# A change to a kernel

A Trainium2 kernel in raw Bass. Each change is traced through the code before it is run; then its result is given, and at the end why.

## The inputs

From the reference program:

~~~python
D_MODEL = 1024
BATCH = 1
SEQ = 512
DEPTH = 1
CHUNK = 64
PLE_DIM = 256
POOL_WIDTH = D_MODEL // 4
POOL_GROUPS = 4
POOL_GROUP_DIM = POOL_WIDTH // POOL_GROUPS
POOL_WINDOWS = (2, 4, 8, 16)
ATTN_HEAD_DIM = 64
ATTN_HEADS = (3 * D_MODEL // 8) // ATTN_HEAD_DIM
ATTN_WIDTH = ATTN_HEADS * ATTN_HEAD_DIM
N_PREV_CHUNKS = 8
BAND_CHUNKS = N_PREV_CHUNKS + 1
REL_CLIP = 128
SSM_WIDTH = D_MODEL - POOL_WIDTH - ATTN_WIDTH
SSM_GROUP_DIM = 16
SSM_GROUPS = SSM_WIDTH // SSM_GROUP_DIM
SSM_STATE = 64
MIX_WIDTH = POOL_WIDTH + ATTN_WIDTH + SSM_WIDTH
IN_PROJ_WIDTH = POOL_WIDTH + 3 * ATTN_WIDTH + SSM_WIDTH
N_EXPERTS = 16
N_EXPERT_GROUPS = 4
EXPERTS_PER_GROUP = N_EXPERTS // N_EXPERT_GROUPS
TOP_K = 2
D_EXPERT = D_MODEL // 4
DN_ALPHA = (2 * DEPTH) ** 0.25
DN_BETA = (8 * DEPTH) ** -0.25
NORM_EPS = 1e-5
kernel_name = 'hybrid_pool_chunkattn_s5_grouped_moe'
~~~

The reference program's inputs, by name, type and shape:

~~~text
x: float32 [1, 512, 1024]
p: float32 [1, 1, 512, 256]
w_in: float32 [1, 1024, 1792]
w_out: float32 [1, 1024, 1024]
w_pool: float32 [1, 4, 64, 64]
pool_scale: float32 [1, 256]
rel_bias: float32 [1, 6, 257]
ssm_a_re: float32 [1, 24, 64]
ssm_a_im: float32 [1, 24, 64]
ssm_log_dt: float32 [1, 24]
ssm_b_re: float32 [1, 24, 64, 16]
ssm_b_im: float32 [1, 24, 64, 16]
ssm_c_re: float32 [1, 24, 16, 64]
ssm_c_im: float32 [1, 24, 16, 64]
ssm_d: float32 [1, 384]
w_glu: float32 [1, 384, 384]
b_glu: float32 [1, 384]
g_pool: float32 [1, 256]
g_attn: float32 [1, 384]
g_ssm: float32 [1, 384]
ln1_g: float32 [1, 1024]
ln1_b: float32 [1, 1024]
ln2_g: float32 [1, 1024]
ln2_b: float32 [1, 1024]
w_router: float32 [1024, 16]
router_bias: float32 [16]
w_exp_gate: float32 [1, 16, 1024, 256]
w_exp_up: float32 [1, 16, 1024, 256]
w_exp_down: float32 [1, 16, 256, 1024]
w_ple_gate: float32 [1, 1024, 1024]
w_ple_proj: float32 [1, 256, 1024]
~~~

## The kernel

This version passes the check below. Parts that the changes do not touch are left out, as marked.

~~~python
from contextlib import ExitStack
import numpy as np
import concourse.bass as bass
from concourse import mybir
F32 = mybir.dt.float32
F32R = mybir.dt.float32r
I32 = mybir.dt.int32
ALU = mybir.AluOpType
ACT = mybir.ActivationFunctionType
AX = mybir.AxisListType
P = 128
D = 1024
T = 512
NT = T // P
KD = D // P
POOL_W, ATT_W, SSM_W = 256, 384, 384
# ... lines 17 to 33 left out
LATE = 2
# ... lines 35 to 75 left out
def trunk(nc, io, out):
    with ExitStack() as ctx:
# ... lines 78 to 82 left out
        RA = sb("region_a", [P, 14336])
        RB = sb("region_b", [P, 8192])
        RC = sb("region_c", [P, 9600])
        RE = sb("region_e", [P, 4096])
        RF = sb("region_f", [P, 4096])
        RG = sb("region_g", [P, 4096])
        RH = sb("region_h", [P, 7680])
# ... lines 90 to 97 left out
        ln_mv = sb("ln_mv", [P, NT, 2])
        ln_rs = sb("ln_rs", [P, NT, 2])
# ... lines 100 to 104 left out
        w_ssm = RA[:, O_SSM:O_SSM + KD * 384].rearrange("p (k n) -> p k n", k=KD)
        w_q = RA[:, O_Q:O_Q + KD * 384].rearrange("p (k n) -> p k n", k=KD)
        w_k = RA[:, O_K:O_K + KD * 384].rearrange("p (k n) -> p k n", k=KD)
        w_v = RA[:, O_V:O_V + KD * 384].rearrange("p (k n) -> p k n", k=KD)
        w_up = RA[:, O_PL:O_PL + KD * 256].rearrange("p (k n) -> p k n", k=KD)
        prob = RA[:, 0:7680].rearrange("p (r n) -> p r n", r=HEADS)
        w_glu = RA[:, 12288:13440].rearrange("p (k n) -> p k n", k=3)
# ... lines 112 to 131 left out
        xT = RE[:, :].rearrange("p (k t) -> p k t", k=KD)
        hdT = RE[:, :].rearrange("p (k t) -> p k t", k=KD)
        hg = RE[:, :].rearrange("p (r n) -> p r n", r=4)
# ... lines 135 to 137 left out
        xh = RF[:, :].rearrange("p (t d) -> p t d", t=NT)
# ... lines 139 to 141 left out
        probT = [home.rearrange("p (r n) -> p r n", r=2) for home in (RG[:, 0:2560], RA[:, 0:2560], RA[:, 2560:5120])]
# ... lines 143 to 159 left out
        lng2 = RH[:, 5120:6144]
        lnb2 = RH[:, 6144:7168]
        ple_t = RH[:, 5120:6144]
        rtT = RH[:, 6144:6144 + T]
        sq2 = RA[:, 9216:10240].rearrange("p (r n) -> p r n", r=2)
        ebuf = [RA[:, 0:6144], RB[:, 0:6144], RA[:, 6144:12288], RC[:, 0:6144]]
# ... lines 166 to 172 left out
        pg_hi = over("ple_gate_upper", KD * D, A0 + 4 * 6144)
        pg_lo = over("ple_gate_lower", KD * D, C0)
        H_AT = (A0 + 4 * 4096, R0, R0 + 4 * 2048, B0 + 4 * 6144)
        h_hi = [over(f"hidden_upper{t}", D, H_AT[t]) for t in range(NT)]
        h_lo = [over(f"hidden_lower{t}", D, H_AT[t] + 4 * D) for t in range(NT)]
# ... lines 178 to 181 left out
        gelu_lo = over("gelu_lower", 3 * T, H0 + 4 * 1536)
        dn_hi_last = over("down_upper_last", 2048, A0)
        dn_lo = [over(f"down_lower{b}", 2 * D, E0[b] + 4 * 4096) for b in range(4)]
        gu_hi = over("gate_up_upper", KS * 2 * DE, H0)
        x_hi = [over(f"tokens_upper{r}", KS * P, G0 + 4 * (1024 * r + (KD - KS) * P)) for r in range(2)]
        x_lo = over("tokens_lower", KS * P, H0 + 4 * 4096)
        act_hi = [over(f"act_upper{r}", DE, C0 + 4 * (6144 + 768 * r + 512)) for r in range(2)]
        act_lo = [over(f"act_lower{r}", DE, C0 + 4 * (7680 + DE * r)) for r in range(2)]
        bank = [ctx.enter_context(nc.psum_tensor(f"bank{i}", [P, 512], F32)) for i in range(8)]
        def dram(name, shape, dt=F32):
            return nc.dram_tensor(name, shape, dt, kind="Internal").ap()
        u_d = dram("u_scratch", (CH, SSM_W, NC))
        y_d = dram("y_scratch", (CH, SSM_W, NC))
        h_d = dram("h_scratch", (T, D))
        inv_d = dram("slot_scratch", (SLOT_TILES * P, 2), I32)
        zero_d = dram("zero_scratch", (P, D))
        ye_d = dram("expert_scratch", (2 * T, D))
        dt_, expo, ang, turns, angr, sinf, sinh = (
            sm[:, lo:lo + w] for lo, w in ((0, 36), (36, 48), (84, 48), (132, 48), (180, 48), (228, 48), (276, 48)))
        u8 = sm[:, 324:348].rearrange("p (r q) -> p r q", r=2)
        mag8 = sm[:, 348:360]
        r_s = rt[:, 0:NT * NE]
        r_sel = rt[:, 1024:1024 + (NT + 1) * NE].rearrange("p (t e) -> p t e", t=NT + 1)
        eps_t = sb("eps_t", [P, 1])
        io_t = sb("io_t", [P, 2 * NT], I32)
        pad_t = sb("pad_t", [P, 2 * SLOT_TILES], I32)
        slot_i = sb("slot_i", [P, 2 * NT], I32)
        pair_w = RH[:, 4864:4864 + 4 * NT].rearrange("p (t k o) -> p t k o", k=2, o=2)
        pair_i = RH[:, 4864:4864 + 4 * NT].bitcast(I32).rearrange("p (t o) -> p t o", o=2)
        inv_w = RH[:, 4896:4896 + 2 * SLOT_TILES].rearrange("p (e o) -> p e o", o=2)
        inv_i = RH[:, 4896:4896 + 2 * SLOT_TILES].bitcast(I32).rearrange("p (e o) -> p e o", o=2)
        tok_t = RH[:, 4960:4960 + SLOT_TILES].bitcast(I32)
# ... lines 214 to 219 stand in the diff
        yl_lo = [over(f"late_lower{i}", D, B0 + 4 * ((2 * i + 1) * D)) for i in range(LATE)]
        cur_t = sb("cur_t", [P, 2], I32)
        over_i = sb("over_i", [1, 8], I32)
        e_off = sb("e_off", [P, NE])
        io_o = sb("io_o", [P, OVER])
        wgt = sb("wgt", [P, 2, NT])
        S = {n: sem(n) for n in (
            "x_in0 x_in1 x_in2 x_in3 wqk_in wv_in wup_in small_in par_in rb_in gp_in wglu_in rc_in "
            "wo_in wpg_in wpp_in ln_in xh_in "
            "const_set dve_step act_step gp_step uT_done qk_done pool_in_done v_done rates_in bx_ready bxT_done "
            "kern_in kern_done rot_ready xrot_done "
            "u_out u_back m0_in s_ready s_moved y_evac y_out y_back yin_ready gelu_done glu_lo_set glu_sig ssm_done "
            "pool_ready pool_mixed pe_u pe_qk pe_pool pe_v pe_bxT pe_kern pe_x pe_s pe_pt pe_pv pe_pm pe_y "
            "pe_glu s_read s_max p_exp p_norm pt_evac pv_evac sq_done sq_added pe_sq rms_sqrt x_scaled wo_read pe_wo "
            "ang trig rt_by_token sel_ready gu_hi_set gu_lo_set z_ready ln_sqrt h_ready pe_hT hT_evac h_out0 h_out1 h_out2 h_out3 pe_rt sig_rt pe_cnt slots_ready inv_put "
            "inv_back tok_ready ye_zero ple_hi_set ple_lo_set pe_pg pe_pp ple_sig ple_done "
# ... lines 236 to 242 stand in the diff
        eu_v = io["w_exp_up"].rearrange("e (p k) n -> e p (k n)", k=KD)
        ed_v = io["w_exp_down"].rearrange("e (p k) n -> e p (k n)", k=2)
        @block.sync
        def _(sp):
            def load(dst, src, signal):
                sp.dma_start(dst, src).then_inc(S[signal], 16)
            xv = io["xT"].rearrange("(p k) t -> p k t", k=KD)
            for i in range(4):
                ks = slice(FIRST_K[i], FIRST_K[i + 1])
                load(xT[:, ks, :], xv[:, ks, :], f"x_in{i}")
                load(w_ssm[:, ks, :], w_in_v[:, ks, POOL_W + 3 * ATT_W:IN_W], f"x_in{i}")
            load(par[:, C_BRE:SSM_COLS], io["ssm_par"][:, C_BRE:SSM_COLS], "par_in")
            load(w_q, w_in_v[:, :, POOL_W:POOL_W + ATT_W], "wqk_in")
            load(w_k, w_in_v[:, :, POOL_W + ATT_W:POOL_W + 2 * ATT_W], "wqk_in")
            load(w_up, w_in_v[:, :, 0:POOL_W], "wup_in")
            load(rbias, io["rel_tab"], "rb_in")
            load(w_v, w_in_v[:, :, POOL_W + 2 * ATT_W:POOL_W + 3 * ATT_W], "wv_in")
            sp.wait_ge(S["const_set"], 1)
            sp.dma_start(zero_d, RH[:, 3072:3072 + D]).then_inc(S["ye_zero"], 16)
            sp.wait_ge(S["ye_zero"], 16)
            sp.wait_ge(S["kern_done"], 2)
            for i in range(2):
                for j in range(CH):
                    sp.dma_start(m0_of(i)[GD * j:GD * (j + 1), :, j:CH, :], kern[32 * i:32 * i + GD, :, 0:CH - j, :]).then_inc(S["m0_in"], 16)
            sp.wait_ge(S["pe_x"], 1)
            load(rcnt, io["rcnt"], "rc_in")
            sp.wait_ge(S["s_ready"], 1)
            sv = s_in.rearrange("p (q r) c -> p q r c", r=2)
            for r in range(2):
                for par_ in range(2):
                    sp.dma_start(sv[64 * r:64 * r + 64, :, par_, :],
                                 x_tmp[64 * par_:64 * par_ + 64, r, :].rearrange("p (q c) -> p q c", q=Q)).then_inc(S["s_moved"], 16)
# ... lines 275 to 286 left out
            load(xh, io["x"].rearrange("(t p) d -> p t d", p=P), "xh_in")
# ... lines 288 to 300 left out
            sp.wait_ge(S["sq_added"], 5)
            def load_expert(b, e, first=False):
                sp.dma_start(ebuf[b][:, 0:2048], eg_v[e]).then_inc(S[f"e_in{b}"], 16)
                sp.dma_start(ebuf[b][:, 2048:4096], eu_v[e]).then_inc(S[f"e_in{b}"], 16)
                sp.dma_start(ebuf[b][:, 4096:6144], ed_v[e]).then_inc(S[f"e_in{b}"], 16)
            sp.dma_start(ebuf[0][:, 0:2048], eg_v[0]).then_inc(S["e_in0"], 16)
            sp.dma_start(ebuf[0][:, 2048:4096], eu_v[0]).then_inc(S["e_in0"], 16)
            for c in range(2 * NT):
                sp.dma_start(ye_d[c * P:(c + 1) * P, :], zero_d).then_inc(S["ye_zero"], 16)
            for t in range(NT):
                sp.wait_ge(S["h_ready"], t + 1)
                sp.dma_start(h_d[t * P:(t + 1) * P, :], xh[:, t, :]).then_inc(S[f"h_out{t}"], 16)
            sp.wait_ge(S["pe_wo"], 2 * NT)
            load_expert(1, 1)
            sp.wait_ge(S["pe_pg"], 2)
            sp.dma_start(ebuf[0][:, 4096:6144], ed_v[0]).then_inc(S["e_in0"], 16)
            sp.wait_ge(S["pe_pg"], 2 * NT)
            load_expert(2, 2)
            load_expert(3, 3)
            sp.wait_ge(S["ple_done"], 2 * NT)
            load(lng2, io["ln"][2:3, :].partition_broadcast(P), "ln2_in")
            load(lnb2, io["ln"][3:4, :].partition_broadcast(P), "ln2_in")
            for e in range(NE - 4):
                sp.wait_ge(S["pe_gu"], e + 1)
                sp.dma_start(ebuf[e % 4][:, 0:2048], eg_v[e + 4]).then_inc(S[f"e_in{e % 4}"], 16)
                sp.dma_start(ebuf[e % 4][:, 2048:4096], eu_v[e + 4]).then_inc(S[f"e_in{e % 4}"], 16)
                if e >= 1:
                    sp.wait_ge(S["pe_dn"], e)
                    sp.dma_start(ebuf[(e - 1) % 4][:, 4096:6144], ed_v[e + 3]).then_inc(S[f"e_in{(e - 1) % 4}"], 16)
            sp.wait_ge(S["pe_dn"], NE - 4)
            sp.dma_start(ebuf[3][:, 4096:6144], ed_v[NE - 1]).then_inc(S["e_in3"], 16)
            yv = ye_d.rearrange("(t p k) d -> t k p d", p=P, k=2)
# ... lines 333 to 339 stand in the diff
            sp.wait_ge(S["pe_dn"], NE + 1)
            with sp.If(n_over > 0):
                with sp.Fori(0, OVER) as o:
                    with sp.If(o < n_over):
                        e = sp.value_load(over_i[0:1, bass.ds(o + 1, 1)], min_val=0, max_val=NE - 1)
                        sp.wait_ge(S["o_col"], o + 1)
                        sp.dma_start(ebuf[0][:, 0:2048], eg_v[bass.ds(e, 1)].rearrange("o p n -> p (o n)")).then_inc(S["o_in"], 16)
                        sp.dma_start(ebuf[0][:, 2048:4096], eu_v[bass.ds(e, 1)].rearrange("o p n -> p (o n)")).then_inc(S["o_in"], 16)
                        sp.dma_start(ebuf[0][:, 4096:6144], ed_v[bass.ds(e, 1)].rearrange("o p n -> p (o n)")).then_inc(S["o_in"], 16)
                        sp.wait_ge(S["o_out"], 16 * (o + 1))
                        sp.sem_inc(S["o_round"], 1)
            for i, t in enumerate((0, 1, 2, 3)):
                sp.wait_ge(S["o_dve"], i + 1)
                sp.dma_start(out[t * P:(t + 1) * P, :], xh[:, t, :]).then_inc(S["out_st"], 16)
            sp.wait_ge(S["out_st"], 16 * NT)
        @block.gpsimd
        def _(gp):
            n = [0]
            def link(ins):
                n[0] += 1
                ins.then_inc(S["gp_step"], 1)
                gp.wait_ge(S["gp_step"], n[0])
            g = nc.gpsimd
            link(g.memset(ident[:], 0.0))
            link(g.memset(ones[:], 1.0))
            link(g.affine_select(out=ident[:], in_=ident[:], compare_op=ALU.not_equal, fill=1.0, base=0,
                                 pattern=[[-1, P]], channel_multiplier=1))
            link(g.affine_select(out=tri[:], in_=ones[:], compare_op=ALU.is_gt, fill=0.0, base=0,
                                 pattern=[[1, P]], channel_multiplier=-1))
            link(g.memset(w_pl[:], 0.0))
            link(g.tensor_tensor(fold[:], ident[:, 0:NE], ident[:, 32:32 + NE], ALU.add))
            link(g.tensor_tensor(fold[:], fold[:], ident[:, 64:64 + NE], ALU.add))
# ... lines 372 to 437 left out
            def scale_x(t):
                g.tensor_scalar(xh[:, t, :], xh[:, t, :], ALPHA, None, ALU.mult).then_inc(S["x_scaled"], 1)
# ... lines 440 to 450 left out
            for i in range(NT):
                for k in range(2):
                    gp.indirect_dma_start(
                        out=inv_d, out_offset=bass.IndirectOffsetOnAxis(ap=slot_i[:, 2 * i + k:2 * i + k + 1], axis=0),
                        in_=pair_i[:, 2 * i + k, :], in_offset=None,
                        bounds_check=SLOT_TILES * P - 1, oob_is_err=False).then_inc(S["inv_put"], 16)
            gp.wait_ge(S["inv_put"], 16 * (2 * NT + 1))
            gp.dma_start(inv_i, inv_d.rearrange("(c p) o -> p c o", p=P), allow_slow_non_contiguous=True).then_inc(S["inv_back"], 16)
            def gather(dst, idx, signal):
                gp.indirect_dma_start(out=dst, out_offset=None, in_=h_d,
                                      in_offset=bass.IndirectOffsetOnAxis(ap=idx, axis=0),
                                      bounds_check=T - 1, oob_is_err=False).then_inc(S[signal], 16)
            def scatter(idx, src, signal):
                gp.indirect_dma_start(out=ye_d, out_offset=bass.IndirectOffsetOnAxis(ap=idx, axis=0),
                                      in_=src, in_offset=None,
                                      bounds_check=2 * T - 1, oob_is_err=False).then_inc(S[signal], 16)
            gp.wait_ge(S["tok_ready"], 1)
            for t in range(NT):
                gp.wait_ge(S[f"h_out{t}"], 16)
            gp.wait_ge(S["ye_zero"], 16 * (2 * NT + 1))
            for e in range(4):
                gp.wait_ge(S["pe_pg"], 4 if e < 2 else 6)
                gather(hg[:, e, :], tok_t[:, e:e + 1], f"hg_in{e}")
            for e in range(NE):
                if e + 4 < NE:
                    gp.wait_ge(S["pe_hgT"], e + 1)
                    gather(hg[:, e % 4, :], tok_t[:, e + 4:e + 5], f"hg_in{e % 4}")
                if e < NE - LATE:
                    gp.wait_ge(S["ye_evac"], 2 * e + 2)
                    scatter(inv_i[:, e, 0:1], y_e[e % 4], f"ye_out{e % 4}")
            n_over = gp.value_load(over_i[0:1, 0:1], min_val=0, max_val=OVER)
            for b in range(4):
# ... lines 483 to 494 stand in the diff
                with gp.Fori(0, OVER) as o:
                    with gp.If(o < n_over):
                        gp.wait_ge(S["o_col"], o + 1)
                        gp.sem_inc(S["o_round"], 1)
                        gather(hg[:, 0, :], cur_t[:, 0:1], "o_hg")
                        gp.wait_ge(S["o_ye"], 2 * o + 2)
                        gp.sem_inc(S["o_round"], 1)
                        scatter(cur_t[:, 1:2], y_e[0], "o_out")
                        gp.wait_ge(S["o_out"], 16 * (o + 1))
                        gp.sem_inc(S["o_round"], 1)
                for k in range(2):
                    for t in range(NT):
                        gp.dma_start(xh[:, t, :], yv[t, k], accum_op=ALU.add).then_inc(S["o_acc"], 16)
                    gp.wait_ge(S["o_acc"], 16 * NT * (3 + k))
        @block.scalar
        def _(ac):
            a = nc.scalar
            n = [0]
            def link(ins):
                n[0] += 1
                ins.then_inc(S["act_step"], 1)
                ac.wait_ge(S["act_step"], n[0])
            ac.dma_start(par[:, 0:C_BRE], io["ssm_par"][:, 0:C_BRE]).then_inc(S["rates_in"], 16)
            ac.dma_start(vec[:], io["vec"]).then_inc(S["small_in"], 16)
            ac.dma_start(w_rt[:], io["w_router"].rearrange("(p k) n -> p k n", k=KD)).then_inc(S["small_in"], 16)
            def gain(m):
                return vec[:, V_GAIN + m:V_GAIN + m + 1]
            ac.wait_ge(S["rates_in"], 16)
            link(a.activation(dt_[:], par[:, C_LDT:C_LDT + NG], ACT.Exp))
            ac.wait_ge(S["ang"], 1)
            link(a.activation(expo[:], expo[:], ACT.Exp))
            link(a.activation(sinf[:], angr[:], ACT.Sin))
            a.activation(sinh[:], angr[:], ACT.Sin, scale=0.5).then_inc(S["trig"], 1)
            ac.wait_ge(S["small_in"], 32)
            for m in range(2):
                link(a.activation(ps_gain[:, m:m + 1], vec[:, V_PS + m:V_PS + m + 1], ACT.Copy, scale=gain(m)))
            ac.wait_ge(S["par_in"], 16)
            link(a.activation(par[64:P, C_CA:C_CB], par[64:P, C_CA:C_CB], ACT.Copy, scale=-1.0))
            link(a.activation(par[:, C_CB:SSM_COLS], par[:, C_CB:SSM_COLS], ACT.Copy, scale=-1.0))
# ... lines 534 to 562 left out
            def exps(h):
                ac.wait_ge(S["s_max"], h + 1)
                for i in range(NT):
                    o, w = PROB_AT[i], (i + 1) * P
                    blk = prob[:, h, o:o + w]
                    last = a.activation(blk, blk, ACT.Exp, bias=att_mx[:, h, i:i + 1],
# ... lines 569 to 590 left out
            def pv_copy(pair, dst):
                ac.wait_ge(S["pe_pv"], pair + 1)
                a.activation(hdT[:, 2 + pair, :], bank[PV_BANKS[pair]][:], ACT.Copy, scale=gain(2 + pair)).then_inc(S["pv_evac"], 1)
                a.activation(dst, bank[PV_BANKS[pair]][:], ACT.Square).then_inc(S["sq_done"], 1)
            def gate(m):
                ac.wait_ge(S["pe_glu"], m + 1)
                a.activation(sgl[:, m, :], bank[GLU_BANKS[m]][:], ACT.Sigmoid, bias=vec[:, V_BG + m:V_BG + m + 1]).then_inc(S["glu_sig"], 1)
# ... lines 598 to 638 left out
            for m in range(2):
                ac.wait_ge(S["pe_pm"], m + 1)
                a.activation(hdT[:, m, :], bank[PM_BANKS[m]][:], ACT.Copy, scale=ps_gain[:, m:m + 1]).then_inc(S["pool_mixed"], 1)
            ssm_square(2, sq2[:, 1, :])
            a.activation(ssum[0], bank[PM_BANKS[0]][:], ACT.Square, scale=vec[:, V_PS:V_PS + 1]).then_inc(S["sq_done"], 1)
            ac.wait_ge(S["sq_added"], 1)
            a.activation(sq2[:, 0, :], bank[PM_BANKS[1]][:], ACT.Square, scale=vec[:, V_PS + 1:V_PS + 2]).then_inc(S["sq_done"], 1)
# ... lines 646 to 651 left out
            for k in PG_ORDER:
                if k == PG_ORDER[-1]:
                    ac.wait_ge(S["sq_added"], 5)
                a.activation(pg_hi[:, k * D:(k + 1) * D], w_pg[:, k, :], ACT.Copy).then_inc(S["ple_hi_set"], 1)
            ac.wait_ge(S["pe_sq"], 1)
            for g in range(3):
                a.activation(rms_r[:, g, :], bank[4][:, g * NT:(g + 1) * NT], ACT.Sqrt, bias=eps_t[:],
                             scale=[1.0 / POOL_W, 1.0 / SSM_W, 1.0 / ATT_W][g]).then_inc(S["rms_sqrt"], 1)
# ... lines 660 to 667 left out
            def ple_gate(k):
                ac.wait_ge(S["pe_pg"], k + 1)
                if k >= 2:
                    ac.wait_ge(S["ple_done"], k - 1)
# ... lines 672 to 674 left out
            for t in range(NT):
                ac.wait_ge(S["z_ready"], t + 1)
                a.activation(ln_rs[:, t, 0:1], ln_mv[:, t, 1:2], ACT.Sqrt, bias=eps_t[:]).then_inc(S["ln_sqrt"], 1)
# ... lines 678 to 721 left out
            def y_copy(e, halves):
# ... lines 723 to 726 left out
                for half in halves:
                    a.activation(y_e[b][:, half * 512:half * 512 + 512], bank[B_DN[half]][:], ACT.Copy,
                                 scale=inv_w[:, e, 1:2]).then_inc(S["ye_evac"], 1)
            def late_upper(i, half, banks):
                a.activation(yl_hi[i][:, half * 512:half * 512 + 512], bank[banks[half]][:], ACT.Copy,
                             scale=inv_w[:, NE - LATE + i, 1:2]).then_inc(S["yh_set"], 1)
            ac.wait_ge(S["ple_lo_set"], KD + NT)
            hgT_copy(0, 0)
            ac.wait_ge(S["pe_pp"], 2 * NT)
            gate_up_upper(0, 1)
            ple_gate(2 * NT - 1)
            for e in range(NE):
                expert(e, e % 4, e // 4 + 1, last=(e == NE - 1))
                if 1 <= e < NE - 1:
                    y_copy(e - 1, (0, 1))
            ac.wait_ge(S["pe_dn"], NE - 1)
            for half in range(2):
                late_upper(0, half, B_DN)
            for half in range(2):
                ac.wait_ge(S["pe_dn"], NE + half)
                late_upper(1, half, B_TOK)
            n_over = ac.value_load(over_i[0:1, 0:1], min_val=0, max_val=OVER)
            with ac.If(n_over > 0):
                with ac.Fori(0, OVER) as o:
                    with ac.If(o < n_over):
                        ac.wait_ge(S["o_t"], o + 1)
                        for u in range(2):
                            a.activation(hgT[:, 0, 4 * u:4 * u + 4, :], bank[B_TOK[u]][:].rearrange("p (k s) -> p k s", k=4),
                                         ACT.Copy).then_inc(S["o_te"], 1)
                        ac.wait_ge(S["o_gu"], o + 1)
                        a.activation(act_e[:, 0, 0, :], bank[B_GU[0]][:, 0:DE], ACT.Silu).then_inc(S["o_si"], 1)
                        ac.wait_ge(S["o_at"], o + 1)
                        a.activation(act_e[:, 0, 2, :], bank[B_ACT[0]][:, 0:DE], ACT.Copy).then_inc(S["o_ae"], 1)
            def deviation(t):
                ac.wait_ge(S["z2_ready"], t + 1)
                a.activation(RA[:, (8 + t) * D:(9 + t) * D], xh[:, t, :], ACT.Square, bias=ln_mv[:, t, 0:1],
# ... lines 763 to 778 stand in the diff
            def project(bank_i, w, m, signal):
                for k in range(KD):
                    last = mm(bank[bank_i][:], w[:, k, m * P:(m + 1) * P], xT[:, k, :], start=(k == 0), stop=(k == KD - 1))
                last.then_inc(S[signal], 1)
            for k in range(KD):
                if k in FIRST_K:
                    pe.wait_ge(S[f"x_in{FIRST_K.index(k)}"], 32)
                for m in range(3):
                    last = mm(bank[m][:], w_ssm[:, k, m * P:(m + 1) * P], xT[:, k, :], start=(k == 0), stop=(k == KD - 1))
                    if k == KD - 1:
                        last.then_inc(S["pe_u"], 1)
            def qk(n):
                name, m = QK_ORDER[n]
                project(QK_BANKS[n], w_q if name == "q" else w_k, m, "pe_qk")
            def v_tile(t, bank_i):
                for k in range(KD):
                    last = mm(bank[bank_i][:, 0:ATT_W], xT[:, k, t * P:(t + 1) * P], w_v[:, k, :], start=(k == 0), stop=(k == KD - 1))
                last.then_inc(S["pe_v"], 1)
            def scores(pair):
                def part(odd, tile):
                    b, c = SCORE_AT[odd][tile]
                    w = (tile + 1) * P
                    rows = slice(64 * odd, 64 * odd + 64)
                    return mm(bank[b][:, c:c + w], qT[rows, pair, tile * P:(tile + 1) * P], kT[rows, pair, 0:w], start=True, stop=True)
                part(0, 1).then_inc(S["pe_s"], 1)
                part(1, 3)
                part(0, 3)
                part(1, 2)
                part(0, 2)
                part(1, 0)
                part(0, 0)
                pe.wait_ge(S["pe_s"], 2 * pair + 1)
# ... lines 811 to 960 left out
            def turn_h(t):
                pe.wait_ge(S["h_ready"], t + 1)
                for u in range(2):
# ... lines 964 to 967 left out
                    for i in range(4):
                        last = nc.tensor.transpose(bank[4 + u][:, i * P:(i + 1) * P], xh[:, t, 4 * u + i:D:KD], ident[:])
                    last.then_inc(S["pe_hT"], 1)
            def ple_gate(k):
                t, half = k // 2, k % 2
                if k >= 2:
                    pe.wait_ge(S["ple_done"], k - 1)
# ... lines 975 to 978 left out
                for c in range(KD):
                    w = slice(c * D + half * 512, c * D + half * 512 + 512)
# ... lines 981 to 985 left out
            def ple_proj(k):
                t, half = k // 2, k % 2
                if k >= 2:
                    pe.wait_ge(S["ple_done"], k - 1)
# ... lines 990 to 1028 left out
            def turn_tokens(r):
                for k in range(KD):
                    last = nc.tensor.transpose(bank[B_TOK[k // 4]][:, (k % 4) * P:(k % 4 + 1) * P], hg[:, r, k:D:KD], ident[:])
# ... lines 1032 to 1062 left out
            def down_split(b, r, w_hi=dn_hi, banks=B_DN, signal=None):
                w_lo = dn_lo[b]
                for half in range(2):
                    terms = [(k, x, w) for x, w in ((act_hi, w_hi), (act_hi, w_lo), (act_lo, w_hi)) for k in range(2)]
                    for i, (k, x, w) in enumerate(terms):
                        if signal is not None and half == 0 and i == 4:
                            pe.wait_ge(S["aT_evac"], NE)
                        last = mm(bank[banks[half]][:], x[r][:, k * P:(k + 1) * P], w[:, k * D + half * 512:k * D + half * 512 + 512],
# ... lines 1071 to 1084 left out
            def expert(e, b, loads, first=False, last=False):
# ... lines 1086 to 1093 left out
                if not first:
                    pe.wait_ge(S["aT_evac"], e)
                    if isinstance(e, int) and e == 1:
                        pe.wait_ge(S["ple_done"], 2 * NT)
# ... lines 1098 to 1108 left out
                for b in range(4):
                    expert(4 * blk + b, b, blk + 1)
            for e in range(NE - 4, NE):
                expert(e, e % 4, NE // 4, last=(e == NE - 1))
            pe.wait_ge(S["aT_hi"], NE)
            pe.wait_ge(S["dn_lo_set"], NE)
            down_split(3, 1, dn_hi_last, B_TOK, "pe_dn")
            n_over = pe.value_load(over_i[0:1, 0:1], min_val=0, max_val=OVER)
            with pe.If(n_over > 0):
                pe.wait_ge(S["yh_set"], 4)
                pe.wait_ge(S["yl_set"], 6)
                with pe.Fori(0, OVER) as o:
                    with pe.If(o < n_over):
                        pe.wait_ge(S["o_hg"], 16 * (o + 1))
                        turn_tokens(0).then_inc(S["o_t"], 1)
                        pe.wait_ge(S["o_te"], 2 * (o + 1))
                        pe.wait_ge(S["o_in"], 48 * (o + 1))
                        gate_up(0, 0).then_inc(S["o_gu"], 1)
                        pe.wait_ge(S["o_a"], o + 1)
                        turn_act(0).then_inc(S["o_at"], 1)
                        pe.wait_ge(S["o_ae"], o + 1)
                        down(0, 0).then_inc(S["o_dn"], 1)
                        pe.wait_ge(S["o_ye"], 2 * o + 2)
            def to_tokens(t, half, i, start, stop):
                for n_, y in enumerate((yl_hi[i], yl_lo[i])):
                    last = mm(bank[OH_BANKS[t][half]][:], onehot[i][:, t * P:(t + 1) * P], y[:, half * 512:half * 512 + 512],
                              start=(start and n_ == 0), stop=(stop and n_ == 1))
                return last
            def both_halves(t, i, stop):
                for half in range(2):
                    if i == 1 and t == 0:
                        pe.wait_ge(S["yh_set"], 3 + half)
# ... lines 1141 to 1148 stand in the diff
                for half in range(2):
                    mm(bank[OH_BANKS[t][half]][:], ident[:], y_two[:, t, half * 512:half * 512 + 512], start=True, stop=False)
                if t == 0:
                    pe.wait_ge(S["yh_set"], 2)
                    pe.wait_ge(S["yl_set"], 4)
                both_halves(t, 0, False)
                both_halves(t, 1, True).then_inc(S["pe_dn"], 1)
        @block.vector
        def _(dv):
            v = nc.vector
            tt, ts, stt = v.tensor_tensor, v.tensor_scalar, v.scalar_tensor_tensor
            n = [0]
            def link(ins):
                n[0] += 1
                ins.then_inc(S["dve_step"], 1)
                dv.wait_ge(S["dve_step"], n[0])
            def cmul(o_r, o_i, a_r, a_i, b_r, b_i, t):
                link(tt(t, a_i, b_i, ALU.mult))
                link(tt(o_r, a_r, b_r, ALU.mult))
                link(tt(o_r, o_r, t, ALU.subtract))
                link(tt(t, a_r, b_i, ALU.mult))
                link(tt(o_i, a_i, b_r, ALU.mult))
                link(tt(o_i, o_i, t, ALU.add))
            link(v.memset(eps_t[:], EPS))
            dv.wait_ge(S["rates_in"], 16)
            dv.wait_ge(S["act_step"], 1)
            are, aim = par[:, C_ARE:C_ARE + NG], par[:, C_AIM:C_AIM + NG]
            link(tt(expo[:, 0:NG], are, dt_[:], ALU.mult))
            link(tt(ang[:, 0:NG], aim, dt_[:], ALU.mult))
            link(ts(expo[:, NG:NG + Q], expo[:, 0:Q], float(CH), None, ALU.mult))
            link(ts(ang[:, NG:NG + Q], ang[:, 0:Q], float(CH), None, ALU.mult))
            link(ts(turns[:], ang[:], 1.0 / (2 * np.pi), ROUND, ALU.mult, ALU.add))
            link(ts(turns[:], turns[:], -ROUND, None, ALU.add))
            for part in (PI2_A, PI2_B, PI2_C):
                link(stt(ang[:], turns[:], -part, ang[:], ALU.mult, ALU.add))
# ... lines 1184 to 1201 left out
            link(v.reciprocal(c1, c1))
# ... lines 1203 to 1238 left out
            def add_bias(h):
# ... lines 1240 to 1245 left out
                for i in range(NT):
# ... lines 1247 to 1252 left out
                    last = stt(prob[:, r, o + old:o + old + near], bank[b][:, c + old:c + old + near], HD ** -0.5,
# ... lines 1254 to 1262 left out
            def normalise(h):
                dv.wait_ge(S["p_exp"], h + 1)
                r = h
                link(v.reciprocal(att_sm[:, r, :], att_sm[:, r, :]))
# ... lines 1267 to 1324 left out
            for m in range(3):
                stt(yT[:, m, :], uT[:, m, :], vec[:, V_D + m:V_D + m + 1], yT[:, m, :], ALU.mult, ALU.add).then_inc(S["yin_ready"], 1)
# ... lines 1327 to 1337 left out
            for i, k in enumerate(PG_ORDER):
                dv.wait_ge(S["ple_hi_set"], i + 1)
                tt(pg_lo[:, k * D:(k + 1) * D], w_pg[:, k, :], pg_hi[:, k * D:(k + 1) * D], ALU.subtract).then_inc(S["ple_lo_set"], 1)
            dv.wait_ge(S["rms_sqrt"], 3)
            link(v.reciprocal(rms_r[:], rms_r[:]))
            dv.wait_ge(S["ln_in"], 32)
            def normalise_rows(t, signal, sqrt_signal, count):
                link(v.reciprocal(ln_rs[:, t, 1:2], ln_rs[:, t, 0:1]))
                link(ts(xh[:, t, :], xh[:, t, :], ln_mv[:, t, 0:1], ln_rs[:, t, 1:2], ALU.subtract, ALU.mult))
                link(tt(xh[:, t, :], xh[:, t, :], lng, ALU.mult))
                tt(xh[:, t, :], xh[:, t, :], lnb, ALU.add).then_inc(S[signal], 1)
# ... lines 1349 to 1352 left out
            for t in range(NT):
                dv.wait_ge(S["x_scaled"], t + 1)
                for half_ in range(2):
                    dv.wait_ge(S["pe_wo"], 2 * t + half_ + 1)
                    cols = slice(half_ * 512, half_ * 512 + 512)
                    for group in range(3):
                        last = stt(xh[:, t, cols], bank[WO_AT[half_][group]][:], rms_r[:, group, t:t + 1], xh[:, t, cols], ALU.mult, ALU.add)
# ... lines 1360 to 1363 left out
                    link(v.bn_stats(ln_st[:, t, 6 * half_:6 * half_ + 6], xh[:, t, cols]))
                v.bn_aggr(ln_mv[:, t, :], ln_st[:, t, :]).then_inc(S["z_ready"], 1)
                dv.wait_ge(S["ln_sqrt"], t + 1)
                normalise_rows(t, "h_ready", "ln_sqrt", t + 1)
# ... lines 1368 to 1370 left out
            def ple_sum(k):
# ... lines 1372 to 1379 left out
                stt(xh[:, t, cols], xh[:, t, cols], ALPHA, ple_t[:, cols], ALU.mult, ALU.add).then_inc(S["ple_done"], 1)
# ... lines 1381 to 1429 left out
            link(v.reciprocal(wsum, wsum))
# ... lines 1431 to 1442 left out
            for k in (2, 3):
                link(stt(more, cnt, float(CAP * k), more, ALU.is_gt, ALU.add))
# ... lines 1445 to 1495 left out
                dv.wait_ge(S["aT_hi"], e + 1)
                tt(act_lo[b % 2][:], bank[B_ACT[b % 2]][:, 0:DE], act_hi[b % 2][:], ALU.subtract).then_inc(S["aT_evac"], 1)
                dv.wait_ge(S["dn_hi_set"], e + 1)
                tt(dn_lo[b][:], ebuf[b][:, 4096:6144], dn_hi[:], ALU.subtract).then_inc(S["dn_lo_set"], 1)
            def step(e, b, last=False):
                gate_times_up(e, b % 2)
                if not last:
                    gate_up_lower(e + 1, (b + 1) % 4)
                    lower_parts(e, b)
                else:
                    dv.wait_ge(S["dn_hi_set"], NE)
                    tt(dn_lo[b][:], ebuf[b][:, 4096:6144], dn_hi_last[:], ALU.subtract).then_inc(S["dn_lo_set"], 1)
                    dv.wait_ge(S["aT_hi"], NE)
                    tt(act_lo[b % 2][:], bank[B_ACT[b % 2]][:, 0:DE], act_hi[b % 2][:], ALU.subtract).then_inc(S["aT_evac"], 1)
            gate_up_lower(0, 0)
            ple_sum(2 * NT - 1)
            for e in range(4):
                step(e, e)
            with dv.Fori(1, NE // 4 - 1) as blk:
                for b in range(4):
                    step(4 * blk + b, b)
            def late_lower(i, half, banks):
                dv.wait_ge(S["yh_set"], 2 * i + half + 1)
                cols = slice(half * 512, half * 512 + 512)
                stt(yl_lo[i][:, cols], bank[banks[half]][:], inv_w[:, NE - LATE + i, 1:2], yl_hi[i][:, cols],
                    ALU.mult, ALU.subtract).then_inc(S["yl_set"], 1)
            for e in range(NE - 4, NE):
                step(e, e % 4, last=(e == NE - 1))
                if e < NE - 2:
                    i = e - (NE - 4)
                    ts(onehot[i][:], t_iota, tok_f[:, i:i + 1], None, ALU.is_equal).then_inc(S["yl_set"], 1)
# ... lines 1527 to 1532 stand in the diff
                with dv.Fori(0, OVER) as o:
                    with dv.If(o < n_over):
                        v.tensor_copy(cur_t[:, 0:1], tok_t[:, bass.ds(o + NE, 1)])
                        v.tensor_copy(cur_w, inv_w[:, bass.ds(o + NE, 1), 1])
                        v.tensor_copy(cur_t[:, 1:2], inv_i[:, bass.ds(o + NE, 1), 0]).then_inc(S["o_col"], 1)
                        dv.wait_ge(S["o_si"], o + 1)
                        tt(act_e[:, 0, 1, :], act_e[:, 0, 0, :], bank[B_GU[0]][:, DE:2 * DE], ALU.mult).then_inc(S["o_a"], 1)
                        dv.wait_ge(S["o_dn"], o + 1)
                        ts(y_e[0][:, 0:512], bank[B_DN[0]][:], cur_w, None, ALU.mult).then_inc(S["o_ye"], 1)
                        ts(y_e[0][:, 512:1024], bank[B_DN[1]][:], cur_w, None, ALU.mult).then_inc(S["o_ye"], 1)
                        dv.wait_ge(S["o_out"], 16 * (o + 1))
                        dv.sem_inc(S["o_round"], 1)
# ... lines 1545 to 1579 stand in the diff
        w = v.reshape(Q, 2, NS, -1).transpose(1, 2, 0, 3)
        return w.reshape(P, Q, -1)
    def stacked(re, im):
        w = np.stack([re, im]).reshape(2, G, NS, -1).transpose(0, 2, 1, 3)
        return w.reshape(P, G, -1)
    def both(v):
        return np.concatenate([pair(v), stacked(v, v)], axis=1).reshape(P, -1)
    ldt = np.repeat(a["ssm_log_dt"][0][:, None], NS, axis=1)
    c_re, c_im = (a[k][0].transpose(0, 2, 1) for k in ("ssm_c_re", "ssm_c_im"))
    par = np.concatenate([both(a["ssm_a_re"][0]), both(a["ssm_a_im"][0]), both(ldt), both(a["ssm_b_re"][0]), both(a["ssm_b_im"][0]),
                          stacked(c_re, c_im).reshape(P, -1), stacked(c_im, c_re).reshape(P, -1)], axis=1)
    def cols(v):
        return v.reshape(-1, P).T
    order = np.arange(SSM_W).reshape(G, GD).T.reshape(-1)
    mixed = np.concatenate([np.arange(POOL_W + ATT_W), POOL_W + ATT_W + order])
    projected = np.concatenate([np.arange(IN_W - SSM_W), IN_W - SSM_W + order])
    gains = np.concatenate([a["g_pool"][0], a["g_attn"][0], a["g_ssm"][0]])[mixed]
    vec = np.concatenate([cols(a["ssm_d"][0][order]), cols(a["b_glu"][0][order]), cols(gains), cols(a["pool_scale"][0]),
                          np.repeat(a["router_bias"][None], P, axis=0), np.repeat(a["rel_bias"][0][:, -1][None], P, axis=0)], axis=1)
    rel = np.arange(P)[:, None] + P - np.arange(2 * P)[None, :]
    tab = a["rel_bias"][0][:, np.clip(rel, -REL, REL) + REL]
    windows = np.repeat([2, 4, 8, 16], 64).reshape(2, P).T[:, :, None]
    rcnt = (1.0 / np.minimum(np.arange(T) + 1, windows)).astype(np.float32)
    return {
        "xT": a["x"][0].T, "x": a["x"][0], "pT": a["p"][0, 0].T, "w_in": a["w_in"][0][:, projected], "w_out": a["w_out"][0][mixed],
        "w_pool": a["w_pool"][0], "rel_tab": tab.transpose(1, 0, 2), "ssm_par": par, "vec": vec, "rcnt": rcnt,
        "w_glu": a["w_glu"][0][order][:, order], "w_router": a["w_router"],
        "ln": np.stack([a["ln1_g"][0], a["ln1_b"][0], a["ln2_g"][0], a["ln2_b"][0]]),
        "w_exp_gate": a["w_exp_gate"][0], "w_exp_up": a["w_exp_up"][0], "w_exp_down": a["w_exp_down"][0],
        "w_ple_gate": a["w_ple_gate"][0], "w_ple_proj": a["w_ple_proj"][0],
    }
def kernel(**inputs):
# ... lines 1612 to 1616 left out
    out = nc.dram_tensor("out", (T, D), F32, kind="ExternalOutput").ap()
    trunk(nc, io, out)
    r = run_bass_kernel_spmd(nc, [{"in_" + k: v for k, v in arrays.items()}], core_ids=[0])
    return r.results[0]["out"].reshape(1, T, D)
~~~

## The check

Each version is built for the chip and then run in the instruction-level simulator with its race detector on. The run must end, and the outputs must be finite and agree with the reference within bounds. A version can fail by a data race, a semaphore race, a deadlock, NaN or inf, wrong values, a read of memory that it has not written, or a refusal by the build. The simulator fills memory that was never written with NaN and refuses most reads of bytes that still belong to an earlier tile.

## Change 1, to the kernel above

~~~diff
--- before.py
+++ after.py
@@ -214,6 +214,7 @@
         tok_f = RH[:, 4992:4992 + LATE]
         cur_w = RH[:, 5000:5001]
         y_two = RB[:, 4096:8192].rearrange("p (t d) -> p t d", t=NT)
+        y_one = RA[:, 2048:4096].rearrange("p (t d) -> p t d", t=2)
         t_iota = RH[:, 7168:7168 + T]
         onehot = [over(f"onehot{i}", T, C0 + 4 * (8192 + i * T)) for i in range(LATE)]
         yl_hi = [over(f"late_upper{i}", D, B0 + 4 * (2 * i * D)) for i in range(LATE)]
@@ -236,7 +237,7 @@
             "e_in0 e_in1 e_in2 e_in3 hg_in0 hg_in1 hg_in2 hg_in3 ye_out0 ye_out1 ye_out2 ye_out3 pe_hgT hgT_evac pe_gu silu_done a_ready "
             "pe_aT aT_evac pe_dn ye_evac yh_set yl_set y2_in "
             "o_col o_in o_hg o_t o_te o_gu o_si o_a o_at o_ae o_dn o_ye o_out o_round aT_hi dn_hi_set dn_lo_set "
-            "y_in0 y_in1 y_in2 y_in3 o_acc z2_ready ln2_in rs2_ready var2_done xhat_done o_dve out_st").split()}
+            "y_in0 y_in1 y_in2 y_in3 o_acc z2_ready ln2_in one_added var2_done o_dve out_st").split()}
         block = ctx.enter_context(nc.Block())
         w_in_v = io["w_in"].rearrange("(p k) n -> p k n", k=KD)
         eg_v = io["w_exp_gate"].rearrange("e (p k) n -> e p (k n)", k=KD)
@@ -333,7 +334,11 @@
             sp.wait_ge(S["pe_dn"], NE - LATE)
             for b in range(4):
                 sp.wait_ge(S[f"ye_out{b}"], 16 * ((NE - LATE - 1 - b) // 4 + 1))
-            for t in range(NT):
+            for t in range(2):
+                sp.dma_start(y_two[:, t, :], yv[t, 1]).then_inc(S[f"y_in{t}"], 16)
+                sp.dma_start(y_one[:, t, :], yv[t, 0]).then_inc(S[f"y_in{t}"], 16)
+            sp.wait_ge(S["y_in0"], 32)
+            for t in range(2, NT):
                 sp.dma_start(y_two[:, t, :], yv[t, 1]).then_inc(S["y2_in"], 16)
             sp.wait_ge(S["tok_ready"], 1)
             n_over = sp.value_load(over_i[0:1, 0:1], min_val=0, max_val=OVER)
@@ -483,12 +488,14 @@
                 gp.wait_ge(S[f"ye_out{b}"], 16 * ((NE - LATE - 1 - b) // 4 + 1))
             gp.wait_ge(S["ple_done"], 2 * NT)
             yv = ye_d.rearrange("(t p k) d -> t k p d", p=P, k=2)
-            for t in range(NT):
+            gp.wait_ge(S["y_in0"], 32)
+            for t in range(2, NT):
                 gp.dma_start(xh[:, t, :], yv[t, 0], accum_op=ALU.add).then_inc(S[f"y_in{t}"], 16)
             with gp.If(n_over > 0):
                 for t in range(NT):
-                    gp.wait_ge(S[f"y_in{t}"], 16)
-                gp.wait_ge(S["y2_in"], 16 * NT)
+                    gp.wait_ge(S[f"y_in{t}"], 32 if t < 2 else 16)
+                gp.wait_ge(S["y2_in"], 32)
+                gp.wait_ge(S["one_added"], 2)
                 for c in range(2 * NT):
                     gp.dma_start(ye_d[c * P:(c + 1) * P, :], zero_d).then_inc(S["o_acc"], 16)
                 gp.wait_ge(S["o_acc"], 16 * 2 * NT)
@@ -763,16 +770,9 @@
                              accum_out=ln_mv[:, t, 1:2]).then_inc(S["var2_done"], 1)
                 ac.wait_ge(S["var2_done"], t + 1)
                 a.activation(ln_rs[:, t, 0:1], ln_mv[:, t, 1:2], ACT.Sqrt, bias=eps_t[:], scale=1.0 / D).then_inc(S["ln_sqrt"], 1)
-            def x_hat(t):
-                ac.wait_ge(S["rs2_ready"], t + 1)
-                a.activation(xh[:, t, :], xh[:, t, :], ACT.Identity, bias=ln_mv[:, t, 0:1], scale=ln_rs[:, t, 1:2]).then_inc(S["xhat_done"], 1)
             a.preload_act_table(ACT.Sqrt)
-            deviation(0)
-            deviation(1)
-            x_hat(0)
-            deviation(2)
-            x_hat(1)
-            deviation(3)
+            for t in range(NT):
+                deviation(t)
         @block.tensor
         def _(pe):
             mm = nc.tensor.matmul
@@ -1141,8 +1141,11 @@
                         pe.wait_ge(S["yl_set"], 5 + half)
                     last = to_tokens(t, half, i, False, stop)
                 return last
-            pe.wait_ge(S["y2_in"], 16 * NT)
             for t in range(NT):
+                if t < 2:
+                    pe.wait_ge(S[f"y_in{t}"], 32)
+                else:
+                    pe.wait_ge(S["y2_in"], 32)
                 if t == NT - 1:
                     pe.wait_ge(S["yh_set"], 4)
                     pe.wait_ge(S["yl_set"], 6)
@@ -1527,6 +1530,12 @@
             for i, banks in enumerate((B_DN, B_TOK)):
                 for half in range(2):
                     late_lower(i, half, banks)
+            for t in range(2):
+                dv.wait_ge(S[f"y_in{t}"], 32)
+                if t == 0:
+                    dv.wait_ge(S["ple_done"], 2 * NT)
+                tt(xh[:, t, :], xh[:, t, :], y_one[:, t, :], ALU.add).then_inc(S["one_added"], 1)
+            dv.wait_ge(S["one_added"], 2)
             n_over = dv.value_load(over_i[0:1, 0:1], min_val=0, max_val=OVER)
             dv.wait_ge(S["ye_out0"], 16 * NE // 4)
             with dv.If(n_over > 0):
@@ -1545,35 +1554,34 @@
                 dv.wait_ge(S["o_acc"], 16 * NT * 4)
             dv.wait_ge(S["ln2_in"], 32)
             def combine(t):
-                dv.wait_ge(S[f"y_in{t}"], 16)
+                if t >= 2:
+                    dv.wait_ge(S[f"y_in{t}"], 16)
                 dv.wait_ge(S["pe_dn"], NE + 1 + t + 1)
                 for half in range(2):
                     cols = slice(half * 512, half * 512 + 512)
                     link(stt(xh[:, t, cols], bank[OH_BANKS[t][half]][:], 1.0, xh[:, t, cols], ALU.mult, ALU.add,
                              accum_out=ln_st[:, t, half:half + 1]))
                 ts(ln_mv[:, t, 0:1], ln_st[:, t, 0:1], ln_st[:, t, 1:2], -1.0 / D, ALU.add, ALU.mult).then_inc(S["z2_ready"], 1)
-            def scale_rows(t):
+            def centred(t):
+                return RE[:, t * D:(t + 1) * D]
+            def centre(t):
+                link(stt(centred(t), xh[:, t, :], ln_mv[:, t, 0:1], lng2, ALU.add, ALU.mult))
+            def scale(t):
                 dv.wait_ge(S["ln_sqrt"], NT + t + 1)
                 link(v.reciprocal(ln_rs[:, t, 1:2], ln_rs[:, t, 0:1]))
-                tt(ln_mv[:, t, 0:1], ln_mv[:, t, 0:1], ln_rs[:, t, 1:2], ALU.mult).then_inc(S["rs2_ready"], 1)
+                stt(xh[:, t, :], centred(t), ln_rs[:, t, 1:2], lnb2, ALU.mult, ALU.add).then_inc(S["o_dve"], 1)
             combine(0)
+            centre(0)
+            scale(0)
             combine(1)
-            scale_rows(0)
+            centre(1)
+            scale(1)
             combine(2)
-            scale_rows(1)
-            def affine(t):
-                dv.wait_ge(S["xhat_done"], t + 1)
-                link(tt(xh[:, t, :], xh[:, t, :], lng2, ALU.mult))
-                tt(xh[:, t, :], xh[:, t, :], lnb2, ALU.add).then_inc(S["o_dve"], 1)
-            affine(0)
+            centre(2)
             combine(3)
-            affine(1)
-            for t in range(2, NT):
-                xg = RE[:, (t - 2) * D:(t - 1) * D]
-                link(stt(xg, xh[:, t, :], ln_mv[:, t, 0:1], lng2, ALU.add, ALU.mult))
-                dv.wait_ge(S["ln_sqrt"], NT + t + 1)
-                link(v.reciprocal(ln_rs[:, t, 1:2], ln_rs[:, t, 0:1]))
-                stt(xh[:, t, :], xg, ln_rs[:, t, 1:2], lnb2, ALU.mult, ALU.add).then_inc(S["o_dve"], 1)
+            scale(2)
+            centre(3)
+            scale(3)
 def _lay_out(inputs):
     a = {k: np.asarray(v) for k, v in inputs.items()}
     def pair(v):
~~~

### Trace

1. The diff, hunk by hunk.
 - `y_one = RA[:, 2048:4096]` is a new view, [P, 2, 1024].
 - The semaphore list drops `rs2_ready` and `xhat_done` and adds `one_added`.
 - SP loads `y_two` and `y_one` for t = 0, 1 on `y_in0`/`y_in1` (32 each), then `y_two` for t = 2, 3 on `y2_in`.
 - GpSimd accumulates into `xh` only for t = 2, 3. Its overflow waits change.
 - ACT loses `x_hat` and runs `deviation` for four t.
 - PE waits per t instead of once.
 - DVE adds `y_one` into `xh[:, 0:2]`.
 - The DVE tail becomes `combine`, `centre`, `scale`, with `centred(t)` in `RE[:, t*D:(t+1)*D]`.

2. Is `RA[:, 2048:4096]` free when SP writes it? It is the up part of `ebuf[0]`, last loaded for expert 12. SP first waits `pe_dn >= NE - LATE` = 14, so the down products of experts 0 to 13 are finished and expert 12's gate/up matmuls with them. `dn_hi_last` starts at A0 with 2048 elements, which is columns 0:2048 at four bytes each. `deviation` writes columns 8192:12288. The overflow load of `ebuf[0]` comes after `o_col`, which DVE raises only after `dv.wait_ge(S["one_added"], 2)`. No printed owner clashes.

3. Do the source rows in `ye_d` hold their values? SP waits `ye_out0..3` at 64, 64, 48, 48, which is 4+4+3+3 = 14 scatters, all that are issued before the late experts. `yv[t, 0]` and `yv[t, 1]` are [128, 1024], as are the destinations.

4. Semaphore counts. `y_in0` gets two DMAs of 16, and SP, GpSimd, PE and DVE all wait for 32. `y_in1` is the same, on PE, DVE and in the overflow branch. `y2_in` gets 32 from t = 2, 3 and is waited at 32. `y_in2` and `y_in3` get 16 each and are waited at 16. Every wait asks for the complete sum, so a partial completion of one DMA cannot satisfy it.

5. Can the additions into `xh` collide? DVE handles t = 0, 1 after `ple_done >= 8`, so its own `ple_sum` writes are complete. GpSimd's DMAs handle t = 2, 3, which are disjoint columns. With `n_over > 0`, GpSimd waits for `one_added` 2 before it later accumulates into all four tiles, and for `y_in0..3` and `y2_in` before it zeroes `ye_d`. Each reader of `ye_d` is covered. After the additions DVE itself waits for `one_added` 2 before `combine(0)` reads `xh`.

6. Is there a cycle? SP's `y_in0` wait depends only on its own two DMAs. GpSimd's depends on SP, and SP depends on the scatters that GpSimd issues earlier. DVE waits `y_in0`/`y_in1` after `late_lower`, and those loads need `pe_dn` 14, which DVE's earlier steps already served. PE never waits for `one_added`. The removed `x_hat` took the wait on `rs2_ready` with it, and `affine` took the wait on `xhat_done`. No orphan wait remains.

7. PE start. For t = 0 it waits for `y_in0` 32 and reads `y_two[:, 0]`; t = 1 uses `y_in1`; t = 2 and 3 use `y2_in` 32. `OH_BANKS` is left out, so its bank assignment is not visible. The waits for the late parts (`yh_set` 2, `yl_set` 4, then 4 and 6) stay. PE raises `pe_dn` to 18, 19, 20, 21 for t = 0..3, and `combine(t)` waits for exactly 18 + t.

8. Does `centred(t)` overwrite tokens still in use? RE holds `hg`, four rows of 1024, and experts 14 and 15 use `hg[2]` and `hg[3]`. `combine(0)` has waited for `pe_dn` 18, which is past the last expert's down product and so past its token transposes. In overflow, `o_acc` 256 comes after the last round. Writing RE there is ordered.

9. ACT against DVE on `xh`. For t = 0 ACT waits `z2_ready` 1, squares `xh[:, 0, :]` and waits `var2_done` 1. It then takes the root and raises `ln_sqrt` to 5. `centre(0)` only reads `xh`, alongside ACT's read. `scale(0)` waits `ln_sqrt >= 5` before it overwrites `xh[:, 0, :]`, so ACT's read is finished. For t = 3 the value is 8. The arithmetic also fits: `ln_mv[..., 0]` is minus the mean, so `(xh + ln_mv) * lng2`, then times the reciprocal root plus `lnb2`, is the layer norm.

10. Next the neighbours of `centre` on its own engine. `combine(0)` ends with
 `ts(ln_mv[:, t, 0:1], ln_st[:, t, 0:1], ln_st[:, t, 1:2], -1.0 / D, ALU.add, ALU.mult).then_inc(S["z2_ready"], 1)`.
 This is not wrapped in `link`, and DVE does not wait for `z2_ready`. The very next DVE instruction is
 `link(stt(centred(t), xh[:, t, :], ln_mv[:, t, 0:1], lng2, ALU.add, ALU.mult))`,
 which reads `ln_mv[:, 0, 0:1]` as its [P, 1] scalar. Does anything order the write before that read? `link` waits after its own instruction, which is too late. The last wait before `ts` covers only the `stt` of half 1.

11. Does engine order suffice? The Trainium skill's VectorE page on the DRAIN says it does not: a [P, 1] statistic used as the next instruction's scalar operand, with no semaphore between, was read stale in every trial. So nothing orders this pair.

12. Did the old text have the same adjacency? There, `combine(0)` was followed by `combine(1)`, whose linked `stt`s completed after that `ts`. Tile 2's `ln_mv` read came after `combine(3)` and `affine(1)`, and tile 3's after `affine(1)` and tile 2's linked operations. Each write had a completed wait behind it. The new order puts `centre(t)` directly behind `combine(t)` for t = 0, 1, 2 and 3, four unordered pairs.

13. The rest of `scale`: `centred(t)` was linked, the reciprocal is linked, and the final `stt` raises `o_dve`, which SP waits for before storing. Operands are SBUF fp32 with all 128 partitions, except the PSUM input of `combine`, one per instruction. These are legal.

14. Weighing. The loads, counts, reuse of RA and RE, and the engine handshakes hold on the printed lines. The fault is the missing wait between DVE's write of the negated mean and its immediate use in `centre`. It is present on every schedule and independent of `n_over`. A detector for unordered accesses should report it at t = 0, before any comparison of values; wrong numbers would be the later consequence. The forecast is a data race on `ln_mv[:, 0, 0:1]`.

Verdict before the run: it fails with a data race (chance of passing: 5 in 100).

### Result

The version failed with a data race.

~~~text
RaceCondition: Single-core race (core 0)
READ(ln_mv) without proper synchronization with prior op WRITE(ln_mv) which is DVE instruction #474, but this READ is only synchronized with DVE instructions through #473.
Prior Instruction I-4137 : DVE TensorScalarPtr wait:S[dve_step]>=195 out=[dt.float32@ln_mv_set:[[8, 128], [1, 1]]] in=[dt.float32@ln_st_set:[[48, 128], [1, 1]], dt.float32@ln_st_set+1:[[48, 128], [1, 1]], -0.0009765625] op0=AluOpType.add reverse0=False op1=AluOpType.mult reverse1=False apply_transpose=False is_tensor_scalar_addr=False is_scalar_tensor_tensor=False is_tensor_tensor_scan=False negate_second_output=False  update:S[z2_ready]++1
Current Instruction I-4138 : DVE TensorScalarPtr out=[dt.float32@region_e_set:[[4096, 128], [1, 1024]]] in=[dt.float32@region_f_set:[[4096, 128], [1, 1024]], dt.float32@ln_mv_set:[[8, 128], [1, 1]], dt.float32@region_h_set+5120:[[7680, 128], [1, 1024]]] op0=AluOpType.add reverse0=False op1=AluOpType.mult reverse1=False apply_transpose=False is_tensor_scalar_addr=False is_scalar_tensor_tensor=True is_tensor_tensor_scan=False negate_second_output=False  update:S[dve_step]++1
~~~

## Trying a fix

Step 10 found this: I-4137, DVE #474, is the unlinked `ts` writing `ln_mv`, and I-4138 is `centre(0)`, synchronized only through #473. A wait on `z2_ready`, already raised by that `ts`, must precede the read; placed inside `centre`, it mends all four tiles.

~~~diff
--- before.py
+++ after.py
@@ -1566,4 +1566,5 @@
                 return RE[:, t * D:(t + 1) * D]
             def centre(t):
+                dv.wait_ge(S["z2_ready"], t + 1)
                 link(stt(centred(t), xh[:, t, :], ln_mv[:, t, 0:1], lng2, ALU.add, ALU.mult))
             def scale(t):
~~~

Each `combine(t)` raises `z2_ready` to t + 1 on the write itself, so the new wait is met before `centre(t)` reads the scalar. The next increment comes from DVE after this wait, so the count is safe and no cycle arises. The remaining risk is a second fault hidden by the first, in the reuse of RA or of the upper half of RE, where some lines are left out; the printed handshakes cover both. Chance of passing: 88 in 100.

The patched version passed the check.

The pass confirms that the wait on `z2_ready` closes the race and that nothing hidden behind it fails the check; the patched version was not run on a chip. The patch cures the fault and keeps the reordering. "mends all four tiles" is one too many: three pairs were unordered, since `scale(2)` and its linked reciprocal stand before `centre(3)`. There the wait adds nothing needed.

## Why change 1 failed

The rule comes from the message and from the Trainium skill's VectorE page: the DRAIN does not make a same-engine read after write safe. The page measured a `tensor_reduce` statistic; here the producer is a tensor-scalar instruction, and this pair was not run on a chip. The rule still points to a stale mean entering the layer norm. Before the change, linked instructions completed between write and read, those of `combine(1)` for tile 0.

The trace in hindsight. The forecast was right. Steps 10 and 11 decided it.

Step 12 is false in "for t = 0, 1, 2 and 3, four unordered pairs". There are three. For t = 3 the order is `combine(3)`, `scale(2)`, `centre(3)`, and the linked reciprocal in `scale(2)` completes after the `ts`.

Step 10 is loosely worded in "covers only the `stt` of half 1": the `dve_step` wait is cumulative and covers the earlier instructions too. The step's point, that the wait does not reach the `ts`, is right.

Step 7 left `OH_BANKS` unseen. The patched version supports, in the simulator only, the closings on loads, counts and reuse of RA and RE; the failing run stopped at the race and settles none of them.

To carry over. When a reordering of Vector instructions moves a reader close behind the writer of its operand, a `[P, 1]` scalar or a tile, look for a DVE wait between them that can pass only after the write is complete. It may be on the writer's own increment, on that of a later DVE instruction, or on that of another engine that waited for the writer. An increment on which only another engine waits, or a `link` on the reader, does not by itself give this order.
